# A change to a kernel

A Trainium2 kernel in raw Bass. Each change is traced through the code before it is run; then its result is given, and at the end why.

## The inputs

From the reference program:

~~~python
D_MODEL = 1024
BATCH = 1
SEQ = 256
DEPTH = 1
CHUNK = 64
N_META = 16
Q_BLOCK = 128
EPS = 1e-6
GLA_HEADS = 4
GLA_DK = 64
GLA_DV = 128
GLA_GATE_RANK = 16
GLA_TAU = 16.0
GLA_QK = GLA_HEADS * GLA_DK
GLA_VW = GLA_HEADS * GLA_DV
MLA_HEADS = 4
MLA_Q_RANK = 256
MLA_KV_RANK = 128
MLA_NOPE = 128
MLA_ROPE = 64
MLA_V = 128
MLA_OUT = MLA_HEADS * MLA_V
ROPE_BASE = 10000.0
D_MIX = GLA_VW + MLA_OUT
IN_WIDTHS = (GLA_QK, GLA_QK, GLA_VW, GLA_VW, GLA_GATE_RANK, MLA_Q_RANK, MLA_KV_RANK, MLA_ROPE)
D_IN = sum(IN_WIDTHS)
N_GROUPS = 8
EXPERTS_PER_GROUP = 8
N_EXPERTS = N_GROUPS * EXPERTS_PER_GROUP
TOP_K = 2
D_EXPERT = 512
MOE_BLOCK = 128
DEPTH_2 = 2
N_MEM = 256
N_MIXERS = 2
D_MIX_2 = D_MODEL
XA_HEADS = 4
XA_HEAD_DIM = D_MODEL // 16
D_XA = XA_HEADS * XA_HEAD_DIM
D_TOK = D_MIX_2 - D_XA
CONV_WIDTH = 3
ML_HEADS = 4
ML_HEAD_DIM = D_TOK // ML_HEADS
ML_CHUNK = 64
QK_CONV_WIDTH = 4
D_FF = 256 * int(math.ceil(8 * D_MODEL / 3 / 256))
LN_EPS = 1e-5
def setup_inputs(seed=0):
    out = dict(first_inputs(seed))
    for name, value in second_inputs(seed + 1).items():
        if name != "x":
            out[name + "_2"] = value
    return out
def setup_inputs(seed=0):
    import zlib
    import numpy as np
    out = dict(_drawn_inputs(seed))
    spreads = {}
    factors = {'gla_out_norm': 17.936,
     'mla_q_norm': 5.203,
     'mla_kv_norm': 6.314,
     'router_group_b': 33.719,
     'router_expert_b': 21.985,
     'head_norm_g_2': 29.938,
     'gla_b_a': 3.688,
     'ffn_norm': 7.242}
    for name, (base, spread) in spreads.items():
        noise = np.random.default_rng([zlib.crc32(name.encode()), seed]).standard_normal(out[name].shape)
        drawn = base * np.exp(spread * noise) if base else spread * noise
        out[name] = __import__('jax').numpy.asarray(drawn.astype(out[name].dtype))
    for name, factor in factors.items():
        out[name] = (out[name] * factor).astype(out[name].dtype)
    return out
~~~

## The kernel

This version passes the check below. Parts that the changes do not touch are left out, as marked.

~~~python
import numpy as np
from contextlib import ExitStack
import concourse.bass as bass
from concourse import mybir
F32 = mybir.dt.float32
I32 = mybir.dt.int32
ALU = mybir.AluOpType
ACT = mybir.ActivationFunctionType
AX = mybir.AxisListType
P = 128
D = 1024
KD = D // P
S = 256
TT = S // P
META = 16
# ... lines 16 to 21 left out
GH, DK, DV = 4, 64, 128
RANK, TAU = 16, 16.0
MH, NOPE, ROPE, MV = 4, 128, 64, 128
QR, KVR = 256, 128
C_Q, C_K, C_V, C_R = 0, 256, 512, 1024
C_A, C_QL, C_KV, C_KR = 1536, 1552, 1808, 1936
# ... lines 28 to 33 stand in the diff
RANKS = S // SLOT
OVER_BLOCKS = ASSIGN // (SLOT + 1)
OVER_QUADS = -(-OVER_BLOCKS // QUAD)
OVER_AT = QUADS // 2
SLOTS = 8
XCHUNKS = 3 * NE
# ... lines 40 to 42 left out
HH, HD = 4, 192
# ... lines 44 to 48 left out
class Chain:
    def __init__(self, sem):
        self.sem, self.n = sem, 0
    def __call__(self, eng, ins):
        self.n += 1
        ins.then_inc(self.sem, 1)
        eng.wait_ge(self.sem, self.n)
    def mark(self, ins):
        self.n += 1
        ins.then_inc(self.sem, 1)
# ... lines 59 to 64 left out
def mid(ap, n):
    return ap.unsqueeze(2).broadcast_to([ap.shape[0], ap.shape[1], n])
def rep(ap, n):
    return ap.unsqueeze(1).broadcast_to([ap.shape[0], n, ap.shape[1]])
# ... lines 69 to 89 left out
class Front:
    def __init__(self, K, M, E, Y):
        self.K, self.M, self.E, self.Y, self.nc, self.ps, self.dram = K, M, E, Y, K.nc, K.ps, K.dram
        sem = K.sem
        self.ld = {n: sem("f_ld_" + n) for n in ("x0", "x1", "meta", "small", "params", "a", "lat", "k", "q", "v", "r", "out", "mem", "kv")}
        self.made, self.shown, self.masked = sem("f_made"), sem("f_shown"), sem("f_masked")
        self.turned, self.proj, self.gla, self.mla, self.mem, self.route = (
            sem("f_" + n) for n in ("turned", "proj", "gla", "mla", "mem", "route"))
        self.a_norm, self.a_proj, self.a_gla, self.a_mla, self.a_mem, self.a_route = (
            sem("f_a_" + n) for n in ("norm", "proj", "gla", "mla", "mem", "route"))
        self.v_u, self.v_ut, self.v_gla, self.v_mla, self.v_route = (sem("f_v_" + n) for n in ("u", "ut", "gla", "mla", "route"))
    def sync(self, sp):
        K, M, Y, ld, dram = self.K, self.M, self.Y, self.ld, self.dram
# ... lines 103 to 142 left out
        for c in range(SLOTS):
# ... lines 144 to 147 left out
            if c == 6:
                sp.wait_ge(self.v_route, V_ROUTE["gexp"])
# ... lines 150 to 155 left out
    def tensor(self, pe):
        K, M, Y, ps, ld = self.K, self.M, self.Y, self.ps, self.ld
# ... lines 158 to 348 left out
        for t in range(TT):
            pe.wait_ge(self.v_route, V_ROUTE["u0"] + t)
# ... lines 351 to 354 left out
        for t in range(TT):
            pe.wait_ge(self.v_route, V_ROUTE["ut0"] + t)
# ... lines 357 to 360 left out
        pe.wait_ge(self.v_route, V_ROUTE["hot"])
# ... lines 362 to 365 left out
        pe.matmul(ps[:, 5, 2 * NE:3 * NE], K.ones[:, :], M.hot[:, 1, :], start=False, stop=True).then_inc(self.route, 1)
# ... lines 367 to 369 left out
        Y, ps = self.Y, self.ps
# ... lines 371 to 380 left out
    def blocks(self, pe):
        K, M, ps = self.K, self.M, self.ps
        pe.wait_ge(self.v_route, V_ROUTE["cmp"])
        pe.matmul(ps[0:1, 7, 0:OVER_QUADS * QUAD], K.ones[0:NE, 0:1], M.cmp[:, :], start=True, stop=True).then_inc(self.route, 1)
    def scalar(self, a):
        K, M, Y, ps, ld, dram = self.K, self.M, self.Y, self.ps, self.ld, self.dram
        def copy(dst, src, sem, **kw):
            a.activation(dst, src, ACT.Copy, **kw).then_inc(sem, 1)
# ... lines 389 to 490 left out
        for t in range(TT):
            a.wait_ge(self.v_route, V_ROUTE["h0"] + t)
# ... lines 493 to 497 left out
        a.wait_ge(self.v_route, V_ROUTE["gexp"])
        a.activation(M.ge8[:, :, :], M.ge8[:, :, :], ACT.Exp).then_inc(self.a_route, 1)
        a.wait_ge(self.v_route, V_ROUTE["dexp"])
# ... lines 501 to 507 left out
        K, ps = self.K, self.ps
# ... lines 509 to 515 left out
    def vector(self, v):
        K, M, ps, ld = self.K, self.M, self.ps, self.ld
# ... lines 518 to 532 left out
        for t in range(TT):
            for b in range(2):
                v.wait_ge(self.turned, 2 * t + b + 1)
                v.tensor_tensor(M.uT[:, 4 * b:4 * b + 4, META + t * P:META + (t + 1) * P], natural(t, b),
                                mid(M.mixg[:, 4 * b:4 * b + 4], P), ALU.mult).then_inc(self.v_ut, 1)
        v.wait_ge(self.turned, 5)
        v.tensor_tensor(M.uT[:, :, 0:META], ps[:, 4, 0:KD * META].rearrange("p (k n) -> p k n", k=KD),
                        mid(M.mixg[:, :], META), ALU.mult).then_inc(self.v_ut, 1)
        x, e, l, b = M.gx, M.ge, M.gl, M.gb
        v.wait_ge(self.proj, PROJ["gate"])
# ... lines 543 to 623 left out
        for t in range(TT):
            v.wait_ge(self.route, ROUTE["h0"] + t)
            v.tensor_tensor(K.h[:, t, :], K.h[:, t, :], ps[:, 4 + 2 * t:6 + 2 * t, :].rearrange("p b n -> p (b n)"),
                            ALU.add).then_inc(self.v_route, 1)
        for t in range(TT):
            v.wait_ge(self.a_route, t + 1)
            c(v.reciprocal(M.rs[:, t:t + 1], M.rs[:, t:t + 1]))
            v.tensor_scalar(K.u[:, t, :].rearrange("p (k n) -> p k n", k=KD), K.h[:, t, :].rearrange("p (n k) -> p k n", k=KD),
                            M.rs[:, t:t + 1], None, ALU.mult).then_inc(self.v_route, 1)
        for t in range(TT):
# ... lines 634 to 638 left out
            i.then_inc(self.v_route, 1)
# ... lines 640 to 644 left out
        v.tensor_tensor(M.ge8[:, :, :], gl, G8(M.t0[:, :], NG), ALU.subtract).then_inc(self.v_route, 1)
# ... lines 646 to 651 left out
        for t in range(TT):
            c(v.tensor_tensor(M.e64[:, t, :].rearrange("p (g e) -> p g e", g=NG), M.lg[:, t, NG:NG + NE].rearrange("p (g e) -> p g e", g=NG),
                              mid(M.gh[:, t, :], EG), ALU.mult))
        c(v.tensor_reduce(M.sel[:, :, :], M.e64[:, :, :].rearrange("p t (g e) -> p t e g", g=NG), AX.X, ALU.add))
        c(v.tensor_reduce(M.m1[:, :], M.sel[:, :, :], AX.X, ALU.max))
        first_hot(M.h1[:, :, :], M.sel[:, :, :], M.m1[:, :])
        c(v.scalar_tensor_tensor(out=M.sel[:, :, :], in0=M.h1[:, :, :], scalar=-BIG, in1=M.sel[:, :, :], op0=ALU.mult, op1=ALU.add))
        c(v.tensor_reduce(M.m2[:, :], M.sel[:, :, :], AX.X, ALU.max))
        v.tensor_tensor(M.ee[:, :], M.m2[:, :], M.m1[:, :], ALU.subtract).then_inc(self.v_route, 1)
        first_hot(M.h2[:, :, :], M.sel[:, :, :], M.m2[:, :])
        for t in range(TT):
            for dst, one in ((M.x1, M.h1), (M.x2, M.h2)):
                i = v.tensor_tensor(dst[:, t, :].rearrange("p (g e) -> p g e", g=NG), mid(M.gh[:, t, :], EG), rep(one[:, t, :], NG), ALU.mult)
        c(i)
        v.tensor_tensor(M.hot[:, :, :], M.x1[:, :, :], M.x2[:, :, :], ALU.add).then_inc(self.v_route, 1)
        v.wait_ge(self.a_route, 4)
        c(v.tensor_reduce(M.gp[:, :], M.ge8[:, :, :], AX.X, ALU.add))
        c(v.tensor_scalar(M.t0[:, :], M.ee[:, :], 1.0, None, ALU.add))
        c(v.tensor_tensor(M.t0[:, :], M.t0[:, :], M.gp[:, :], ALU.mult))
        c(v.reciprocal(K.gate[:, 0, :], M.t0[:, :]))
        c(v.tensor_tensor(K.gate[:, 1, :], K.gate[:, 0, :], M.ee[:, :], ALU.mult))
# ... lines 673 to 697 stand in the diff
        v.tensor_scalar(M.cmp[:, :], K.iota[0:NE, 0:OVER_QUADS * QUAD], M.ecol[:, 0:1], None, ALU.is_ge).then_inc(self.v_route, 1)
# ... lines 699 to 706 stand in the diff
        g.affine_select(out=K.ident[:, :], in_=K.ident[:, :], compare_op=ALU.not_equal, fill=1.0, base=0, pattern=[[-1, P]],
                        channel_multiplier=1).then_inc(self.made, 1)
        g.wait_ge(self.made, 1)
        K.pc(g, g.memset(M.inv128[:, :], 1.0 / 128))
        K.pc(g, g.memset(M.inv256[:, :], 1.0 / 256))
        K.pc(g, g.memset(M.krz[ROPE:P, 0, :], 0.0))
# ... lines 713 to 722 left out
        K.pc(g, g.affine_select(out=K.earlier[:, :], in_=K.ones[:, :], compare_op=ALU.is_gt, fill=0.0, base=0, pattern=[[1, P]],
                                channel_multiplier=-1))
        K.pc(g, g.iota(K.iota_i[:, :], [[1, P]], base=0, channel_multiplier=0))
        K.pc(g, g.tensor_copy(K.iota[:, :], K.iota_i[:, :]))
        g.tensor_scalar(K.iotaq[:, :], K.iota[:, 0:QUADS], float(P), None, ALU.mult).then_inc(self.made, 1)
# ... lines 728 to 739 left out
        g.tensor_tensor(M.rg[:, :, :], M.rg[:, :, :], mid(M.gg[:, :], S), ALU.mult).then_inc(self.masked, 1)
        g.wait_ge(self.masked, 3)
        g.wait_ge(self.mla, MLA["s0"])
        K.pc(g, g.iota(M.i8i[:, :, :], [[0, TT], [1, EG]], base=-EG, channel_multiplier=0))
        K.pc(g, g.tensor_copy(M.i8[:, :, :], M.i8i[:, :, :]))
        K.pc(g, g.iota(M.i32i[:, :, :], [[0, NE], [SLOT, RANKS]], base=0, channel_multiplier=0))
        K.pc(g, g.tensor_copy(M.i32[:, :, :], M.i32i[:, :, :]))
        K.pc(g, g.iota(M.e32i[:, :], [[SLOT, NE]], base=0, channel_multiplier=0))
        K.pc(g, g.tensor_copy(M.e32[:, :], M.e32i[:, :]))
        g.tensor_scalar(M.off[:, :], M.e32[:, :], -1.0, float((NE - 1) * SLOT), ALU.mult, ALU.add).then_inc(self.masked, 1)
class Experts:
    def __init__(self, K, E, N, X, front):
        sem = K.sem
        self.front = front
        self.K, self.E, self.N, self.X, self.nc, self.ps = K, E, N, X, K.nc, K.ps
        self.spent = sem("e_spent")
# ... lines 756 to 761 stand in the diff
         self.o_h_mm, self.o_h_out, self.o_y, self.o_c_mm, self.o_chain, self.o_reuse, self.o_summed) = (
            sem("o_" + n) for n in ("gate_mm", "up_mm", "done", "select", "x_mm", "x_out", "mix_out", "gate", "hid", "h_mm", "h_out",
                                    "y", "c_mm", "chain", "reuse", "summed"))
    def over(self, eng):
        n = OVER_QUADS * QUAD
        eng.wait_ge(self.front.v_route, V_ROUTE["table"])
        return eng.value_load(self.K.table[0:1, n:n + 1], min_val=0, max_val=OVER_BLOCKS)
    def sync(self, sp):
        K, E = self.K, self.E
        src = [K.dram["expert_w_" + kind][0].rearrange("e (p k) n -> e p (k n)", p=P) for kind in ("gate", "up", "down")]
        for c in range(SLOTS, XCHUNKS):
            if c == 3 * QUAD * OVER_AT:
                used = self.over(sp)
                with sp.Fori(0, OVER_QUADS) as q:
                    with sp.If(used > q * QUAD):
                        ex = [sp.value_load(K.table[0:1, bass.ds(q * QUAD + j, 1)], min_val=0, max_val=NE - 1) for j in range(QUAD)]
                        sp.wait_ge(self.spent, c)
# ... lines 779 to 786 left out
            sp.wait_ge(self.spent, c - SLOTS + 1)
            dst = E.W[:, c % SLOTS, :]
            if c >= XCHUNKS - QUAD:
                dst = dst.rearrange("p (e n) -> p e n", e=QUAD)
            sp.dma_start(dst, expert_chunk(K, c)).then_inc(E.arrived[c % SLOTS], 16)
    def tensor(self, pe):
        K, E, N, ps = self.K, self.E, self.N, self.ps
        def gather():
            for k in range(KD):
                for t in range(TT):
                    i = pe.matmul(ps[:, 4 + k // 4, (k % 4) * P:(k % 4 + 1) * P], K.u[:, t, k * P:(k + 1) * P], E.pick[:, t, :],
                                  start=(t == 0), stop=(t == TT - 1))
            return i
        def turn_mix():
# ... lines 801 to 808 stand in the diff
            return i
        def out_of(slot0):
            for f in range(4):
                for c in range(2):
                    for j in range(QUAD):
                        i = pe.matmul(ps[SLOT * j:SLOT * (j + 1), 2 + c, :], E.hT[:, f, SLOT * j:SLOT * (j + 1)],
                                      E.W[:, slot0 + j, f * D + c * 512:f * D + (c + 1) * 512], start=(f == 0), stop=(f == 3))
            return i
        def out_of_slices(c0):
            for f in range(4):
                wait_chunk(c0 + f)
                for c in range(2):
                    for j in range(QUAD):
                        i = pe.matmul(ps[SLOT * j:SLOT * (j + 1), 2 + c, :], E.hT[:, f, SLOT * j:SLOT * (j + 1)],
                                      E.W[:, (c0 + f) % SLOTS, j * D + c * 512:j * D + (c + 1) * 512], start=(f == 0), stop=(f == 3))
                i.then_inc(self.spent, 1)
# ... lines 825 to 831 left out
            return i
        def pick(q):
            pe.wait_ge(self.select, q + 1)
            if q >= 2:
                pe.wait_ge(self.summed, TT * (q - 1))
# ... lines 837 to 842 stand in the diff
        def wait_four(c):
# ... lines 844 to 862 stand in the diff
                pe.transpose(ps[:, 7, 104:170], N.cqr[:, :], K.ident[0:66, 0:66]).then_inc(self.ln_mm, 1)
            wait_four(at + QUAD)
            into(1, (at + QUAD) % SLOTS, q % 2).then_inc(self.spent, QUAD)
            pe.wait_ge(self.hid, q + 1)
            turn_hid().then_inc(self.h_mm, 1)
            pe.wait_ge(self.h_out, q + 1)
            if q < QUADS - 1:
                wait_four(at + 2 * QUAD)
                out_of((at + 2 * QUAD) % SLOTS).then_inc(self.spent, QUAD)
            else:
                out_of_slices(at + 2 * QUAD)
            if q == 0:
                pe.wait_ge(self.ln_out, 1)
            pe.wait_ge(self.y_out, q + 1)
            pe.wait_ge(self.mix_out, min(q + 2, QUADS))
            if q in (1, 2):
                pe.wait_ge(self.front.a_mem, 4 + q)
            combine(q % 2, 0).then_inc(self.c_mm, 1)
            if q < QUADS - 1:
                pe.wait_ge(self.x_out, 2 * q + 4)
            combine(q % 2, 1).then_inc(self.c_mm, 1)
            if q == OVER_AT - 1:
                x = q % 2
                used = self.over(pe)
                with pe.Fori(0, OVER_QUADS) as o:
                    with pe.If(used > o * QUAD):
# ... lines 889 to 893 left out
                        into(0, 0, x).then_inc(self.o_gate_mm, 1)
                        pe.wait_ge(self.o_arrived[1], o * 64 + 64)
                        into(1, QUAD, x).then_inc(self.o_up_mm, 1)
# ... lines 897 to 904 left out
    def scalar(self, a):
        K, E, N, ps, dram = self.K, self.E, self.N, self.ps, self.K.dram
        def mix_copy(x):
            return a.activation(E.mixT[:, x, :, :], ps[:, 6, 0:TT * P].rearrange("p (t n) -> p t n", t=TT), ACT.Copy)
        def mix_out(q):
            a.wait_ge(self.mix_mm, q + 1)
            mix_copy(q % 2).then_inc(self.mix_out, 1)
        mix_out(0)
        a.dma_start(N.lnr[0:8, :], dram["final_norm"].rearrange("(k p) -> k p", p=P)).then_inc(self.ld_ln, 16)
        a.dma_start(N.lnr[8:56, :], dram["ln_g_2"].rearrange("l i (k p) -> (l i k) p", p=P)).then_inc(self.ld_ln, 16)
        a.dma_start(N.lnr[56:104, :], dram["ln_b_2"].rearrange("l i (k p) -> (l i k) p", p=P)).then_inc(self.ld_ln, 16)
        a.dma_start(N.cqr[0:18, :], dram["conv_w_2"][0].rearrange("j (i p) -> (j i) p", p=P)).then_inc(self.ld_ln, 16)
        a.dma_start(N.cqr[18:66, :], dram["qk_conv_w_2"][0].rearrange("j (i p) -> (j i) p", p=P)).then_inc(self.ld_ln, 16)
        for q in range(QUADS):
            at = 3 * QUAD * q
            a.wait_ge(self.spent, at + QUAD)
            a.activation(E.act[:, :], ps[:, 0, :], ACT.Silu).then_inc(self.gate_out, 1)
            if q < QUADS - 1:
                mix_out(q + 1)
            if q in (1, 2):
                self.front.late_memory_out(a, q)
            if q == 3:
                a.dma_start(N.g[:, :], dram["final_norm"].partition_broadcast(P)).then_inc(self.ld_rows, 16)
            if q == 0:
                a.wait_ge(self.ln_mm, 1)
                a.activation(N.lnT[:, :], ps[:, 7, 0:170], ACT.Copy).then_inc(self.ln_out, 1)
            a.wait_ge(self.h_mm, q + 1)
            a.activation(E.hT[:, :, :], ps[:, 0, :].rearrange("p (f n) -> p f n", f=4), ACT.Copy).then_inc(self.h_out, 1)
            if q == QUADS - 1:
                a.activation(N.warm[:, :], K.eps[:, 3:4], ACT.Sqrt)
            a.wait_ge(self.spent, at + 3 * QUAD)
            a.activation(E.y[:, :], ps[:, 2:4, :].rearrange("p b n -> p (b n)"), ACT.Copy).then_inc(self.y_out, 1)
            if q == OVER_AT - 1:
                x = q % 2
                used = self.over(a)
                with a.Fori(0, OVER_QUADS) as o:
# ... lines 941 to 950 left out
    def vector(self, v, early_sums):
        K, E, N, ps = self.K, self.E, self.N, self.ps
        def hots(slot):
            for t in range(TT):
                for n in range(2):
                    v.tensor_scalar(E.one[:, n, t, :], K.iota[:, :], slot(n, t), K.gate[:, n, t:t + 1], ALU.is_equal, ALU.mult)
                    i = v.tensor_scalar(E.one[:, 2 + n, t, :], K.iota[:, :], slot(n, t), None, ALU.is_equal)
            return i
        def blend():
            v.tensor_tensor(E.mix[:, :, :], E.one[:, 0, :, :], E.one[:, 1, :, :], ALU.add)
            return v.tensor_tensor(E.pick[:, :, :], E.one[:, 2, :, :], E.one[:, 3, :, :], ALU.add)
        def gathered(x, b):
            return v.tensor_tensor(E.xT[:, x, 4 * b:4 * b + 4, :], ps[:, 4 + b, :].rearrange("p (k n) -> p k n", k=4),
                                   mid(E.fng[:, 4 * b:4 * b + 4], P), ALU.mult)
# ... lines 965 to 987 stand in the diff
            if q < QUADS - 2 and q != OVER_AT - 1:
                choose(q + 2)
            if q == QUADS - 1:
                early_sums()
            for t in range(TT):
                v.wait_ge(self.c_mm, TT * q + t + 1)
                added(t).then_inc(self.summed, 1)
            if q == OVER_AT - 1:
                x = q % 2
                used = self.over(v)
                with v.Fori(0, OVER_QUADS) as o:
                    with v.If(used > o * QUAD):
                        v.wait_ge(self.mix_mm, q + 2)
                        hots(lambda n, t: K.slot[:, n, t:t + 1]).then_inc(self.o_chain, 1)
                        v.wait_ge(self.o_chain, o * 2 + 1)
                        v.tensor_scalar(K.slot[:, :, :], K.slot[:, :, :], float(-P), None, ALU.add)
                        blend().then_inc(self.o_select, 1)
# ... lines 1005 to 1035 left out
def whole(K, M, E, N, X, Y, out):
    nc, ps, sem, dram, h = K.nc, K.ps, K.sem, K.dram, K.h
    names = ("spent", "used", "sum", "post", "hsum", "tx", "lone", "kept", "act", "hid", "bank", "mv", "root", "zn", "turned", "xt_v", "xt_a", "rows", "sumsq", "stored",
             "ld_lstm")
    s = {n: sem("s_" + n) for n in names}
    arrived = [sem(f"s_arrived{n}") for n in range(RING)]
    xs = {n: sem("x_" + n) for n in ("qx", "xs_mm", "xmax", "xp", "xt_mm", "xt_out", "xo_mm", "xo_out", "xy_mm", "xy_out")}
    cs = {n: sem("c_" + n) for n in ("gate", "pad", "b")}
    ls = {n: sem("l_" + n) for n in ("gates", "na", "lf", "em_in", "em", "row", "pad", "conv", "silu", "va", "og", "bc_mm", "col_mm",
                                     "col", "wt", "masked", "sc_mm", "pt", "num_mm", "hv", "hroot", "ogg", "y", "y_mm", "y_out")}
    front = Front(K, M, E, Y)
# ... lines 1047 to 1057 left out
    E, QE = CW - 1, QW - 1
# ... lines 1059 to 1070 left out
    with nc.Block() as block:
        @block.sync
        def _(sp):
            def load(i, dst, src):
                if i >= RING:
                    sp.wait_ge(s["spent"], i - RING + 1)
                elif i == 0:
                    sp.wait_ge(moe.spent, XCHUNKS - QUAD)
# ... lines 1079 to 1108 left out
        def _(pe):
# ... lines 1110 to 1121 left out
            def ffn(n, j):
                at, t0, t1 = AT_FFN[n], slice(0, P), slice(P, S)
                def product(c, p):
                    bank, lo = GU[p]
                    bank += 4 if c % 2 == 0 else 0
                    for which in range(2):
# ... lines 1128 to 1139 left out
                        if p == 4:
                            mm.then_inc(s["spent"], 1)
# ... lines 1142 to 1148 left out
                def mixed(c):
# ... lines 1150 to 1152 left out
                def down(c, p):
# ... lines 1154 to 1159 left out
                    if p == 4:
                        mm.then_inc(s["spent"], 1)
# ... lines 1162 to 1199 left out
            def group(i, bank):
# ... lines 1201 to 1205 left out
                mm.then_inc(s["spent"], 1)
# ... lines 1207 to 1234 left out
            def out_project(at, tail):
                for t in range(TT):
                    for m in range(2):
                        for n, kk in enumerate(OUT_K):
# ... lines 1239 to 1245 left out
                            if t == 1 and m == 1:
                                mm.then_inc(s["spent"], 1)
                        if 2 * t + m < 3:
                            mm.then_inc(s["bank"], 1)
            def conv():
# ... lines 1251 to 1260 left out
                pe.wait_ge(cs["gate"], 1)
# ... lines 1262 to 1265 left out
                pe.wait_ge(cs["gate"], 2)
# ... lines 1267 to 1270 left out
                pe.wait_ge(cs["gate"], 3)
# ... lines 1272 to 1278 left out
            def lstm():
# ... lines 1280 to 1310 left out
                def token_group(i, bank):
# ... lines 1312 to 1316 left out
                    mm.then_inc(s["spent"], 1)
# ... lines 1318 to 1325 left out
                PART = [(0, 1, 0), (2, 1, 64), (3, 4, 0), (5, 4, 64)]
# ... lines 1327 to 1329 left out
                for st in range(TT):
                    for hh in range(HH):
                        o = ps[:, 4 + hh // 2, (hh % 2) * S:(hh % 2 + 1) * S] if st == 0 else ps[:, 6, hh * P:(hh + 1) * P]
                        A, B, lo = PART[hh]
# ... lines 1334 to 1376 left out
        def _(a):
# ... lines 1378 to 1435 left out
            def conv():
                def gate(g):
                    a.wait_ge(s["spent"], AT_CONV + 2 * g + 2)
                    a.activation(X.cg[:, 2 * g:2 * g + 2, :], ps[:, (1 + 2 * g) % 4, :].rearrange("p (j t) -> p j t", j=2),
                                 ACT.Copy).then_inc(cs["gate"], 1)
# ... lines 1441 to 1448 left out
            def lstm():
# ... lines 1450 to 1469 left out
                for n in range(3):
                    a.wait_ge(s["spent"], AT_LSTM + 11 + n)
# ... lines 1472 to 1478 left out
            for t in range(TT):
                a.wait_ge(moe.summed, TT * (QUADS - 1) + t + 1)
# ... lines 1481 to 1491 left out
        def _(v):
            c = lambda i: K.vc(v, i)
            def sums(j, t, scale, last):
                for m in range(2):
                    if 2 * t + m < 3:
                        v.wait_ge(s["bank"], BANK_AT[j] + 2 * t + m + 1)
                    else:
                        v.wait_ge(s["spent"], last)
# ... lines 1500 to 1503 left out
            def scaled(j, t):
                v.wait_ge(s["root"], TT * (j - 1) + t + 1)
                c(v.reciprocal(N.root[:, t:t + 1], N.root[:, t:t + 1]))
                for m in range(2):
                    hm = h[:, t, m * 512:(m + 1) * 512]
                    v.tensor_scalar(hm, hm, N.mv[:, t, 0:1], N.root[:, t:t + 1], ALU.subtract, ALU.mult).then_inc(s["zn"], 1)
# ... lines 1510 to 1538 left out
            def merged(n, j, scale, last):
                add = lambda t, m, x: K.vc.mark(v.scalar_tensor_tensor(out=h[:, t, m * 512:(m + 1) * 512], in0=x, scalar=scale,
                                                                       in1=h[:, t, m * 512:(m + 1) * 512], op0=ALU.mult, op1=ALU.add))
                after = lambda n: v.wait_ge(K.vc.sem, n)
# ... lines 1543 to 1573 left out
                v.wait_ge(s["spent"], last)
# ... lines 1575 to 1586 left out
            def weight_sums(n, x):
                i, before = AT_FFN[n] + x, sum_before(n, x)
                if before:
# ... lines 1590 to 1592 left out
                    else:
                        v.wait_ge(s["spent"], AT_FFN[m] + y + 1)
                wait_chunk(v, i)
                o = N.sums[:, sum_slot(n, x), :, :]
                if x < 2 * NFC:
                    o, w = o.rearrange("p j (k f) -> p j k f", k=4), w8(i)
                    a11, a12, a21, a22 = w[:, 0:4, 0:P], w[:, 4:8, 0:P], w[:, 0:4, P:FC], w[:, 4:8, P:FC]
                    first = K.vc.mark(v.tensor_tensor(o[:, 0], a21, a22, ALU.add))
                    v.tensor_tensor(o[:, 2], a11, a21, ALU.subtract)
                    v.wait_ge(K.vc.sem, first)
                    c(v.tensor_tensor(o[:, 1], o[:, 0], a11, ALU.subtract))
                    v.tensor_tensor(o[:, 3], a12, o[:, 1], ALU.subtract).then_inc(s["sum"], 1)
                else:
                    w = w2(i)
                    b11, b12, b21, b22 = w[:, 0, 0:512], w[:, 0, 512:D], w[:, 1, 0:512], w[:, 1, 512:D]
                    first = K.vc.mark(v.tensor_tensor(o[:, 0], b12, b11, ALU.subtract))
                    v.tensor_tensor(o[:, 2], b22, b12, ALU.subtract)
                    v.wait_ge(K.vc.sem, first)
                    c(v.tensor_tensor(o[:, 1], b22, o[:, 0], ALU.subtract))
                    v.tensor_tensor(o[:, 3], b21, o[:, 1], ALU.subtract).then_inc(s["sum"], 1)
            def token_sums(n, j):
# ... lines 1614 to 1616 left out
                first = K.vc.mark(v.tensor_tensor(N.xs[:, 0], b12, b11, ALU.subtract))
                v.tensor_tensor(N.xs[:, 2], b22, b12, ALU.subtract)
                v.wait_ge(K.vc.sem, first)
                c(v.tensor_tensor(N.xs[:, 1], b22, N.xs[:, 0], ALU.subtract))
                v.tensor_tensor(N.xs[:, 3], b21, N.xs[:, 1], ALU.subtract).then_inc(s["tx"], 1)
            def ffn(n, j):
                at = AT_FFN[n]
                def post(cc):
                    v.wait_ge(s["spent"], at + 2 * cc + 2)
# ... lines 1626 to 1635 left out
                    one = N.p1[:, cc % 2, :, :]
                    u2 = K.vc.mark(v.tensor_tensor(u(0), one, prod(6), ALU.add))
                    v.tensor_tensor(o(0, 0), one, prod(2), ALU.add)
                    v.wait_ge(K.vc.sem, u2)
                    u3 = K.vc.mark(v.tensor_tensor(u(1), u(0), prod(7), ALU.add))
                    u4 = K.vc.mark(v.tensor_tensor(u(2), u(0), prod(5), ALU.add))
                    v.wait_ge(K.vc.sem, u3)
                    v.tensor_tensor(o(1, 1), u(1), prod(5), ALU.add)
                    v.wait_ge(K.vc.sem, u4)
# ... lines 1645 to 1649 left out
                def hidden_sums(cc):
                    v.wait_ge(s["hid"], NFC * n + cc + 1)
                    if cc >= 4:
                        v.wait_ge(s["spent"], at + 2 * NFC + cc - 3)
                    o, x = N.hs[:, cc % 4], N.hT[:, cc]
                    first = K.vc.mark(v.tensor_tensor(o[:, 0], x[:, 1], x[:, 3], ALU.add))
                    v.tensor_tensor(o[:, 2], x[:, 0], x[:, 1], ALU.subtract)
                    v.wait_ge(K.vc.sem, first)
                    c(v.tensor_tensor(o[:, 1], o[:, 0], x[:, 0], ALU.subtract))
                    v.tensor_tensor(o[:, 3], x[:, 2], o[:, 1], ALU.subtract).then_inc(s["hsum"], 1)
# ... lines 1660 to 1679 left out
            def queries(layer, bank, at):
                v.wait_ge(s["spent"], at + 1)
# ... lines 1682 to 1688 left out
            def attended(layer):
# ... lines 1690 to 1692 left out
                v.tensor_tensor(X.xo[:, :, :].rearrange("p t (h e) -> p (t h) e", h=XH),
                                ps[:, 4, :].rearrange("p (n e) -> p n e", e=XD), mid(X.xsum[:, :], XD), ALU.mult).then_inc(xs["xo_out"], 1)
# ... lines 1695 to 1697 left out
            def conv():
# ... lines 1699 to 1702 left out
                def product(g):
                    v.wait_ge(cs["gate"], g + 1)
                    v.wait_ge(s["spent"], at + 2 * g + 3)
# ... lines 1706 to 1713 left out
                def gated(g):
                    v.wait_ge(s["spent"], at + 8 + g)
# ... lines 1716 to 1729 left out
            def lstm():
# ... lines 1731 to 1742 left out
                def padded(g):
                    v.wait_ge(s["spent"], at + 2 + g)
# ... lines 1745 to 1755 left out
                def values(n):
                    v.wait_ge(s["spent"], at + 8 + n)
                    for t in range(TT):
                        lo = n * FC
                        while lo < (n + 1) * FC:
                            hh, off = divmod(lo, HD)
# ... lines 1762 to 1827 left out
            def early_sums():
                v.wait_ge(moe.spent, XCHUNKS - QUAD + 1)
# ... lines 1830 to 1859 left out
def place(nc, into, prefix, at, end, **shapes):
    for name, (shape, dt) in shapes.items():
        into.tiles[name] = nc.alloc_sbuf_tensor_at(prefix + name, list(shape), dt, offset=at)
        at += -(-int(np.prod(shape[1:])) * 4 // 32) * 32
        assert at <= end, (name, at - end)
    return at
def f(*shape):
    return (shape, F32)
def network(nc, dram, out):
    K = Kit()
    K.nc, K.dram = nc, dram
    with ExitStack() as ctx:
        K.sem = lambda name: ctx.enter_context(nc.semaphore(name))
        K.vc, K.ac, K.pc = Chain(K.sem("v_chain")), Chain(K.sem("a_chain")), Chain(K.sem("p_chain"))
        K.ps = ctx.enter_context(nc.psum_tensor("banks", [P, 8, 512], F32))
        base = -(-nc.sbuf_base // 32) * 32
        size = (nc.sbuf_usable_end - base) // 128 * 128
        ctx.enter_context(nc.sbuf_tensor("arena", [P, size // 4], F32))
        end = base + size
        c0 = place(nc, K, "c_", base, end, ident=f(P, P), ones=f(P, P), earlier=f(P, P), iota=f(P, P), iota_i=((P, P), I32), eps=f(P, 4),
                   iotaq=f(P, QUADS), h=f(P, TT, D), ones4=f(HH, S))
        c1 = place(nc, K, "c_", c0, end, memk=f(64, 2, XH, NM))
        at = place(nc, K, "c_", c1, end, memv=f(P, 2, TT, XH * XD))
        N, E, M, X, Y = Kit(), Kit(), Kit(), Kit(), Kit()
        at = place(nc, N, "n_", at, end, lnT=f(P, 170), stats=f(P, TT, 2, 6), mv=f(P, TT, 2), root=f(P, TT), ss=f(P, TT), warm=f(P, 1))
        at = place(nc, K, "k_", at, end, gate=f(P, 2, TT), slot=f(P, 2, TT), slotq=f(P, QUADS, 2 * TT),
                   table=((1, OVER_QUADS * QUAD + 1), I32))
        work = place(nc, E, "e_", at, end, fng=f(P, KD))
        A = end - SLOTS * 16384
# ... lines 1889 to 1892 left out
        E.arrived = [K.sem(f"e_arrived{n}") for n in range(SLOTS)]
        M.fng = E.fng
# ... lines 1895 to 1913 left out
        w2 = place(nc, M, "w_", w1, A, vM=f(P, GH * DV), kem=f(P, 2, 4, 2 * META))
        w3 = place(nc, M, "w_", w2, A, wqr=f(P, 2, MH, ROPE), wqs=f(P, 2, MH, ROPE), wkvb=f(P, 1024), cos=f(P, L), sin=f(P, L), qlT=f(P, 2, S),
                   kvT=f(P, L))
        w4 = place(nc, M, "w_", w3, A, wr=f(P, KD, NG + NE), br=f(P, NG + NE))
        k0 = max(w4, low + 31 * 1024)
        w4 = place(nc, M, "w_", k0, A, ke=f(P, 2, L), krz=f(P, 2, L))
        w5 = place(nc, M, "w_", w4, A, wa2=f(RANK, GH * DK), late=f(1, P), inv128=f(P, P), inv256=f(P, P),
                   mixg=f(P, KD), ba=f(P, 2), gg=f(P, GH), qg=f(P, 2), kvg=f(P, 1), ss=f(P, TT), rs=f(P, TT), ssM=f(META, 1), rsM=f(META, 1),
                   dec=f(P, 2, NCH + 1), mx=f(P, TT * MH), rsum=f(P, TT * MH), warm=f(P, 1))
        place(nc, Y, "y_", w5, A, memT=f(P, KD, NM))
        place(nc, Y, "y_", w5 - 12288, w5, wk11=f(P, KD, P), wv1=f(P, KD, 256))
        place(nc, M, "q_", low, w0, rT=f(P, KD, S))
        place(nc, M, "q_", w0, w1, rg=f(P, GH, S))
        place(nc, M, "p_", k0, w4, rk=f(P, L), rq=f(P, S))
        place(nc, M, "q_", k0, w4, junk2=f(P, D))
        place(nc, M, "p_", w5, A, rtq=f(P, 2, S))
        place(nc, M, "r_", w2, w3, lg=f(P, TT, NG + NE), t0=f(P, TT), t1=f(P, TT), ge8=f(P, TT, NG), tmp8=f(P, TT, EG),
              gh=f(P, TT, NG), gp=f(P, TT), e64=f(P, TT, NE), sel=f(P, TT, EG), m1=f(P, TT), m2=f(P, TT), h1=f(P, TT, EG),
# ... lines 1932 to 1938 stand in the diff
        n1 = place(nc, E, "e_", n1, w5 - 12288, y=f(P, D))
        place(nc, N, "n_", A - 4096, A, g=f(P, D))
        n1 = place(nc, X, "x_", low, A, b=f(P, D))
        place(nc, X, "x_", work, low, xT=f(P, KD, S))
        xe = place(nc, X, "x_", n1, A - 4096, mixT=f(P, KD, S), qx=f(XD, XH, S), xo=f(P, TT, XH * XD),
              og=f(P, TT, TOK), room=f(P, 10, P), xmx=f(P, TT * XH), xsum=f(P, TT * XH), wgate=f(P, KD, 2 * HH), bg=f(HH, 2), hg=f(P, TOK))
        place(nc, X, "x_", xe, A - 4096, fx=f(HH, S), fe=f(HH, S),
              ar=f(HH, S), Mr=f(HH, S), em=f(HH, S), col=f(P, 16), den=f(P, TT * HH, 1), hst=f(P, 8, 6), hmv=f(P, 8, 2), hrs=f(P, 8))
        place(nc, X, "x_", n1, A - 4096, act=f(P, 2, 4, P), cb=f(P, 2, 4, 2, P), us=f(P, 3, 2, P), xs=f(P, 4, 4, P), p1=f(P, 2, 2, P))
        place(nc, X, "x_", xe, A - 4096, hs=f(P, 4, 4, P))
        place(nc, X, "x_", n1 + 4096, A - 4096, ud=f(P, 3, 512), pd=f(P, 512))
# ... lines 1950 to 1952 left out
        N.xT, N.b, N.act, N.hT, N.cb, N.us, N.xs, N.ud, N.sums, N.hs, N.p1, N.pd = X.xT, X.b, X.act, X.hT, X.cb, X.us, X.xs, X.ud, X.sums, X.hs, X.p1, X.pd
        X.hh = X.pad[:, :, :].rearrange("p i t -> p (i t)")[:, 0:TT * TOK].rearrange("p (t n) -> p t n", t=TT)
        X.cg = X.wt[:, :, :, :].rearrange("p a b t -> p (a b) t")[:, 0:6, :]
        N.junk = E.one[:, :, :, :].rearrange("p n t k -> p (n t k)")
# ... lines 1957 to 1962 left out
def rotary_tables():
    pos = np.concatenate([META + np.arange(S), np.arange(META)]).astype(np.float32)
# ... lines 1965 to 1968 left out
def kernel(**inputs):
# ... lines 1970 to 1974 left out
    dram = {name: nc.dram_tensor("in_" + name, a.shape, mybir.dt.from_np(a.dtype), kind="ExternalInput").ap()
# ... lines 1976 to 1980 left out
~~~

## The check

Each version is built for the chip and then run in the instruction-level simulator with its race detector on. The run must end, and the outputs must be finite and agree with the reference within bounds. A version can fail by a data race, a semaphore race, a deadlock, NaN or inf, wrong values, a read of memory that it has not written, or a refusal by the build. The simulator fills memory that was never written with NaN and refuses most reads of bytes that still belong to an earlier tile.

## Change 1, to the kernel above

~~~diff
--- before.py
+++ after.py
@@ -28,6 +28,7 @@
 D_IN = 2000
 NG, EG, NE, DE = 8, 8, 64, 512
 SLOT = 32
+FAR = 65536.0
 QUAD = P // SLOT
 ASSIGN = S * 2
 QUADS = NE // QUAD
@@ -673,25 +674,34 @@
         v.wait_ge(self.route, ROUTE["rank"])
         rank = ps[:, 5, 0:2 * NE].rearrange("p (t e) -> p t e", t=TT)
         v.tensor_tensor(M.pos[:, :, :], rank, rep(M.e32[:, :], TT), ALU.add)
+        v.tensor_scalar(M.hot[:, :, :], rank, float(SLOT), FAR, ALU.is_ge, ALU.mult)
         c(v.tensor_copy(M.cnt[:, :], ps[:, 5, 2 * NE:3 * NE]))
+        c(v.tensor_tensor(M.e64[:, :, :], M.pos[:, :, :], M.hot[:, :, :], ALU.add))
+        self.marked(v, M.e64, M.first)
+        c(v.tensor_tensor(K.slotq[:, :, :], rep(M.first[:, :, :].rearrange("p n t -> p (n t)"), QUADS), mid(K.iotaq[:, :], 2 * TT),
+                          ALU.subtract))
+    def marked(self, v, pos, slot):
+        K, M = self.K, self.M
+        at = [M.gtm[:, 0:2 * TT * NE // (RANKS - 1) + 1, :].rearrange("p e r -> p (e r)")[:, n * TT * NE:(n + 1) * TT * NE]
+              .rearrange("p (t e) -> p t e", t=TT) for n in range(2)]
+        for n, mark in enumerate((M.x1, M.x2)):
+            i = v.tensor_tensor(at[n], mark[:, :, :], pos[:, :, :], ALU.mult)
+        K.vc(v, i)
+        for n in range(2):
+            i = v.tensor_reduce(slot[:, n, :], at[n], AX.X, ALU.add)
+        K.vc(v, i)
+    def bounds(self, v):
+        K, M, ps = self.K, self.M, self.ps
+        c = lambda i: K.vc(v, i)
         c(v.tensor_tensor(M.gtm[:, :, :], mid(M.cnt[:, :], RANKS - 1), M.i32[:, :, 1:RANKS], ALU.is_gt))
         c(v.tensor_reduce(M.nb[:, :], M.gtm[:, :, :], AX.X, ALU.add))
         c(v.tensor_tensor_scan(M.ends[:, :], K.ones[:, 0:NE], M.nb[:, :], 0.0, ALU.mult, ALU.add))
         c(v.tensor_tensor(M.nb[:, :], M.ends[:, :], M.nb[:, :], ALU.subtract))
+        v.tensor_copy(K.table[:, OVER_QUADS * QUAD:OVER_QUADS * QUAD + 1], M.ends[0:1, NE - 1:NE])
         c(v.scalar_tensor_tensor(out=M.nb[:, :], in0=M.nb[:, :], scalar=float(SLOT), in1=M.off[:, :], op0=ALU.mult, op1=ALU.add))
-        c(v.scalar_tensor_tensor(out=M.e64[:, :, :], in0=rank, scalar=float(SLOT), in1=rep(M.nb[:, :], TT), op0=ALU.is_ge, op1=ALU.mult))
+        c(v.scalar_tensor_tensor(out=M.e64[:, :, :], in0=M.hot[:, :, :], scalar=1.0 / FAR, in1=rep(M.nb[:, :], TT), op0=ALU.mult, op1=ALU.mult))
         c(v.tensor_tensor(M.pos[:, :, :], M.pos[:, :, :], M.e64[:, :, :], ALU.add))
-        for n, mark in ((0, M.x1), (1, M.x2)):
-            i = v.tensor_tensor(mark[:, :, :], mark[:, :, :], M.pos[:, :, :], ALU.mult)
-        c(i)
-        for n, mark in ((0, M.x1), (1, M.x2)):
-            i = v.tensor_reduce(K.slot[:, n, :], mark[:, :, :], AX.X, ALU.add)
-        c(i)
-        c(v.tensor_tensor(K.slotq[:, :, :], rep(K.slot[:, :, :].rearrange("p n t -> p (n t)"), QUADS), mid(K.iotaq[:, :], 2 * TT),
-                          ALU.subtract))
-    def bounds(self, v):
-        K, M, ps = self.K, self.M, self.ps
-        c = lambda i: K.vc(v, i)
+        self.marked(v, M.pos, K.slot)
         c(v.tensor_scalar(K.slot[:, :, :], K.slot[:, :, :], float(-NE * SLOT), None, ALU.add))
         c(v.tensor_tensor(M.e64[0:NE, 0, :], M.ends[0:NE, :], K.ident[0:NE, 0:NE], ALU.mult))
         c(v.tensor_reduce(M.ecol[:, :], M.e64[0:NE, 0, :], AX.X, ALU.add))
@@ -699,8 +709,7 @@
     def table(self, v):
         K, M, ps = self.K, self.M, self.ps
         v.wait_ge(self.route, ROUTE["be"])
-        v.tensor_scalar(K.table[:, 0:OVER_QUADS * QUAD], ps[0:1, 7, 0:OVER_QUADS * QUAD], float(NE - 1), None, ALU.min)
-        v.tensor_copy(K.table[:, OVER_QUADS * QUAD:OVER_QUADS * QUAD + 1], M.ends[0:1, NE - 1:NE]).then_inc(self.v_route, 1)
+        v.tensor_scalar(K.table[:, 0:OVER_QUADS * QUAD], ps[0:1, 7, 0:OVER_QUADS * QUAD], float(NE - 1), None, ALU.min).then_inc(self.v_route, 1)
     def gpsimd(self, g):
         K, M = self.K, self.M
         K.pc(g, g.memset(K.ident[:, :], 0.0))
@@ -756,6 +765,7 @@
         (self.select, self.x_mm, self.x_out, self.mix_mm, self.mix_out, self.gate_out, self.hid, self.h_mm, self.h_out, self.y_out,
          self.c_mm, self.summed) = (sem("e_" + n) for n in ("select", "x_mm", "x_out", "mix_mm", "mix_out", "gate_out", "hid", "h_mm",
                                                             "h_out", "y_out", "c_mm", "summed"))
+        self.mixed = sem("e_mixed")
         self.ld_ln, self.ln_mm, self.ln_out, self.ld_rows = sem("e_ld_ln"), sem("e_ln_mm"), sem("e_ln_out"), sem("e_ld_rows")
         self.o_arrived = [sem("o_arrived0"), sem("o_arrived1")]
         (self.o_gate_mm, self.o_up_mm, self.o_done, self.o_select, self.o_x_mm, self.o_x_out, self.o_mix_out, self.o_gate, self.o_hid,
@@ -801,8 +811,10 @@
             for t in range(TT):
                 i = pe.transpose(ps[:, 6, t * P:(t + 1) * P], E.mix[:, t, :], K.ident[:, :])
             return i
-        def into(b, slot0, x):
+        def into(b, slot0, x, ready=None):
             for k in range(KD):
+                if ready and k % 4 == 0:
+                    pe.wait_ge(self.x_out, ready + k // 4)
                 for j in range(QUAD):
                     i = pe.matmul(ps[SLOT * j:SLOT * (j + 1), b, :], E.xT[:, x, k, SLOT * j:SLOT * (j + 1)],
                                   E.W[:, slot0 + j, k * DE:(k + 1) * DE], start=(k == 0), stop=(k == KD - 1))
@@ -837,6 +849,7 @@
             gather().then_inc(self.x_mm, 1)
             if q:
                 pe.wait_ge(self.mix_out, q)
+            pe.wait_ge(self.mixed, q + 1)
             turn_mix().then_inc(self.mix_mm, 1)
         def wait_chunk(c):
             pe.wait_ge(E.arrived[c % SLOTS], 16 * (c // SLOTS + 1))
@@ -844,19 +857,19 @@
             for n in range(QUAD):
                 wait_chunk(c + n)
         pick(0)
-        self.front.blocks(pe)
         for q in range(QUADS):
             at = 3 * QUAD * q
-            pe.wait_ge(self.x_out, 2 * q + 2)
             if q == 0:
                 pe.wait_ge(self.mix_out, 1)
             wait_four(at)
-            into(0, at % SLOTS, q % 2).then_inc(self.spent, QUAD)
+            into(0, at % SLOTS, q % 2, 2 * q + 1).then_inc(self.spent, QUAD)
             if q < QUADS - 1:
                 pick(q + 1)
             if q in (1, 2):
                 self.front.late_memory(pe, q)
             if q == 0:
+                self.front.blocks(pe)
+            if q == 4:
                 pe.wait_ge(self.ld_ln, 80)
                 pe.wait_ge(self.front.v_route, V_ROUTE["table"])
                 pe.transpose(ps[:, 7, 0:104], N.lnr[:, :], K.ident[0:104, 0:104])
@@ -871,7 +884,7 @@
                 out_of((at + 2 * QUAD) % SLOTS).then_inc(self.spent, QUAD)
             else:
                 out_of_slices(at + 2 * QUAD)
-            if q == 0:
+            if q == 4:
                 pe.wait_ge(self.ln_out, 1)
             pe.wait_ge(self.y_out, q + 1)
             pe.wait_ge(self.mix_out, min(q + 2, QUADS))
@@ -910,11 +923,6 @@
             a.wait_ge(self.mix_mm, q + 1)
             mix_copy(q % 2).then_inc(self.mix_out, 1)
         mix_out(0)
-        a.dma_start(N.lnr[0:8, :], dram["final_norm"].rearrange("(k p) -> k p", p=P)).then_inc(self.ld_ln, 16)
-        a.dma_start(N.lnr[8:56, :], dram["ln_g_2"].rearrange("l i (k p) -> (l i k) p", p=P)).then_inc(self.ld_ln, 16)
-        a.dma_start(N.lnr[56:104, :], dram["ln_b_2"].rearrange("l i (k p) -> (l i k) p", p=P)).then_inc(self.ld_ln, 16)
-        a.dma_start(N.cqr[0:18, :], dram["conv_w_2"][0].rearrange("j (i p) -> (j i) p", p=P)).then_inc(self.ld_ln, 16)
-        a.dma_start(N.cqr[18:66, :], dram["qk_conv_w_2"][0].rearrange("j (i p) -> (j i) p", p=P)).then_inc(self.ld_ln, 16)
         for q in range(QUADS):
             at = 3 * QUAD * q
             a.wait_ge(self.spent, at + QUAD)
@@ -924,8 +932,13 @@
             if q in (1, 2):
                 self.front.late_memory_out(a, q)
             if q == 3:
+                a.dma_start(N.lnr[0:8, :], dram["final_norm"].rearrange("(k p) -> k p", p=P)).then_inc(self.ld_ln, 16)
+                a.dma_start(N.lnr[8:56, :], dram["ln_g_2"].rearrange("l i (k p) -> (l i k) p", p=P)).then_inc(self.ld_ln, 16)
+                a.dma_start(N.lnr[56:104, :], dram["ln_b_2"].rearrange("l i (k p) -> (l i k) p", p=P)).then_inc(self.ld_ln, 16)
+                a.dma_start(N.cqr[0:18, :], dram["conv_w_2"][0].rearrange("j (i p) -> (j i) p", p=P)).then_inc(self.ld_ln, 16)
+                a.dma_start(N.cqr[18:66, :], dram["qk_conv_w_2"][0].rearrange("j (i p) -> (j i) p", p=P)).then_inc(self.ld_ln, 16)
                 a.dma_start(N.g[:, :], dram["final_norm"].partition_broadcast(P)).then_inc(self.ld_rows, 16)
-            if q == 0:
+            if q == 4:
                 a.wait_ge(self.ln_mm, 1)
                 a.activation(N.lnT[:, :], ps[:, 7, 0:170], ACT.Copy).then_inc(self.ln_out, 1)
             a.wait_ge(self.h_mm, q + 1)
@@ -965,23 +978,37 @@
         def added(t):
             return v.tensor_tensor(K.h[:, t, :], K.h[:, t, :], ps[:, 6 - 2 * t:8 - 2 * t, :].rearrange("p b n -> p (b n)"), ALU.add)
         def choose(q):
-            K.vc(v, hots(lambda n, t: K.slotq[:, q, 2 * n + t:2 * n + t + 1]))
+            slot = lambda n, t: K.slotq[:, q, 2 * n + t:2 * n + t + 1]
+            for t in range(TT):
+                i = v.tensor_scalar(E.one[:, 2, t, :], K.iota[:, :], slot(0, t), None, ALU.is_equal)
+            K.vc(v, i)
+            if q:
+                v.wait_ge(self.x_mm, q)
+            for t in range(TT):
+                i = v.scalar_tensor_tensor(out=E.pick[:, t, :], in0=K.iota[:, :], scalar=slot(1, t), in1=E.one[:, 2, t, :],
+                                           op0=ALU.is_equal, op1=ALU.add)
+            i.then_inc(self.select, 1)
+            for t in range(TT):
+                for n in range(2):
+                    i = v.tensor_scalar(E.one[:, n, t, :], K.iota[:, :], slot(n, t), K.gate[:, n, t:t + 1], ALU.is_equal, ALU.mult)
+            K.vc(v, i)
             if q:
                 v.wait_ge(self.mix_mm, q)
-            blend().then_inc(self.select, 1)
+            v.tensor_tensor(E.mix[:, :, :], E.one[:, 0, :, :], E.one[:, 1, :, :], ALU.add).then_inc(self.mixed, 1)
         def x_out(q):
             v.wait_ge(self.x_mm, q + 1)
             for b in range(2):
                 gathered(q % 2, b).then_inc(self.x_out, 1)
         choose(0)
+        x_out(0)
+        choose(1)
         self.front.bounds(v)
-        x_out(0)
-        self.front.table(v)
-        choose(1)
         for q in range(QUADS):
             at = 3 * QUAD * q
             if q < QUADS - 1:
                 x_out(q + 1)
+            if q == 0:
+                self.front.table(v)
             v.wait_ge(self.gate_out, q + 1)
             v.wait_ge(self.spent, at + 2 * QUAD)
             v.tensor_tensor(E.hid[:, :], E.act[:, :], ps[:, 1, :], ALU.mult).then_inc(self.hid, 1)
@@ -1932,10 +1959,10 @@
               h2=f(P, TT, EG), ee=f(P, TT), x1=f(P, TT, NE), x2=f(P, TT, NE), hot=f(P, TT, NE), cnt=f(P, NE),
               gtm=f(P, NE, RANKS - 1), nb=f(P, NE), ends=f(P, NE), ecol=f(NE, 1), cmp=f(NE, OVER_QUADS * QUAD), pos=f(P, TT, NE),
               i8=f(P, TT, EG), i8i=((P, TT, EG), I32), i32=f(P, NE, RANKS), i32i=((P, NE, RANKS), I32), e32i=((P, NE), I32),
-              e32=f(P, NE), off=f(P, NE))
+              e32=f(P, NE), off=f(P, NE), first=f(P, 2, TT))
         n1 = place(nc, E, "e_", low, A, one=f(P, 4, TT, P), pick=f(P, TT, P), mix=f(P, TT, P), mixT=f(P, 2, TT, P), act=f(P, DE),
                    xT=f(P, 2, KD, P), hid=f(P, DE), hT=f(P, 4, P))
-        place(nc, N, "n_", n1, A, lnr=f(104, P), cqr=f(66, P))
+        place(nc, N, "n_", w5 - 12288, w5, lnr=f(104, P), cqr=f(66, P))
         n1 = place(nc, E, "e_", n1, w5 - 12288, y=f(P, D))
         place(nc, N, "n_", A - 4096, A, g=f(P, D))
         n1 = place(nc, X, "x_", low, A, b=f(P, D))
~~~

### Trace

Step 1. Hunks in order.
- FAR = 65536.0 is new.
- Route tail: M.hot is rewritten with the overflow flag. M.e64 and M.first feed K.slotq. `marked` uses M.gtm as scratch. `bounds` now does the overflow arithmetic, K.slot, and column 16 of K.table.
- `table` keeps only the min.
- A new semaphore is self.mixed.
- `into` can wait on x_out per half.
- `pick` waits mixed.
- `blocks` moves into q == 0, and the lnr/cqr transposes (bank 7) move to q == 4.
- On ACT the five ld_ln loads go to q == 3 and the copy to lnT goes to q == 4.
- `choose` is split into select and mixed.
- `bounds` follows x_out(0) and choose(1), and `table` moves into q == 0.
- M.first is added, and lnr/cqr move to w5 - 12288.

Step 2. Numbers: RANKS = 8, OVER_BLOCKS = 512 // 33 = 15, OVER_QUADS = 4, QUADS = 16, OVER_AT = 8. In `marked`, 2*2*64 // 7 + 1 = 37 rows of 7 give 259 elements. The slices 0:128 and 128:256 fit and each becomes (2, 64). Both products are written in full before the reduces read them, with K.vc between. The output slot[:, n, :] is [P, 2].

Step 3. Is overwriting M.hot safe? Its PE readers end at the matmul carrying `.then_inc(self.route, 1)`, and the vector has passed ROUTE["rank"]. Matmuls complete in order. M.pos and M.hot are unchained, but the chained cnt copy follows them on strict-FIFO VectorE. The e64 add comes after that wait.

Step 4. Values. For rank < 32, e64 = pos, so slotq is as before. For rank >= 32 the slot exceeds 65536, and after subtracting at most 15*128 it matches no iota in 0..127. Previously it was pushed to at least 2048, which also matched none. In bounds, hot/FAR is exactly 0 or 1, times nb, which equals the old is_ge product. x1 and x2 are no longer scaled in place, so the second `marked` sees clean marks. K.slot then drops by 2048 as before. All numbers are exact in fp32.

Step 5. Bank 5: gather writes banks 4 and 5 after select 1. The rank and cnt reads are all done by then, and bounds does not touch PSUM.

Step 6. choose by hand.
- q = 0: one[2] for both t, chain wait, then pick = (iota == slot1) + one[2], select = 1. one[0] and one[1], chain wait, mix, mixed = 1.
- q = 1: x_mm >= 1 covers gather(0)'s reads of E.pick. mix_mm >= 1 covers turn_mix(0)'s reads of E.mix.
- q = 9, after the overflow loop: x_mm >= 9 and mix_mm >= 9 were reached by pick(8) in q = 7. The lines after the loop body are left out. The earlier version rewrote pick and mix at that place too.
PE waits select q+1 before gather and mixed q+1 before turn_mix. Each choose raises each semaphore once, so the counts agree through 16. The pick operand form (SBUF tensor, [P, 1] pointer scalar, SBUF tensor) is legal on VectorE, and the printed code uses scalar_tensor_tensor already.

Step 7. Halved waits: into(0) at q waits x_out 2q+1 at k = 0 and 2q+2 at k = 4. `gathered` for b = 0 writes k 0..3 and for b = 1 writes k 4..7, matching. pick(q+1) follows the whole of into, so gather(q+1) cannot overwrite banks 4 and 5 while x_out(q) reads. Between the two halved waits PE writes only bank 0, so the vector read of bank 5 does not meet it.

Step 8. Can q = 0 lock? Vector: choose(0), x_out(0) on x_mm 1, choose(1) on mix_mm 1 (both from pick(0)), then bounds raises cmp. PE: into(0), pick(1) with select and mixed at 2, then blocks on cmp. Vector: x_out(1) on x_mm 2, then table on "be". No wait refers backwards. ACT needs spent 4 and mix_mm 2, then h_mm 1 and spent 12.

Step 9. Bank 7 at q = 0: the next writer is combine(0), after `pe.wait_ge(self.hid, q + 1)`. hid 1 follows table(v) on the vector, so its read is done. At q = 4, the last reader is added(0) of q = 3. pick(5) waits summed >= TT*4 = 8, which covers it. After the transposes, `pe.wait_ge(self.ln_out, 1)` holds combine until ACT has read. ACT issued ld_ln at q = 3 (5 * 16 = 80), so PE's wait is met. M.cmp is read by blocks before the first E.y write, which needs spent 12.

Step 10. Does E.xT, now written before bounds, cover the r_ tiles? From low: one 4096, pick 1024, mix 1024, mixT 2048, act 2048, so xT is 10240..18432, and hid and hT end at 22528. w2 is in unseen lines, but rT (8192), rg (4096) and vM+kem (3072) give w2 >= low+15360. The old lnr/cqr lay at low+22528..23552 and loaded after mix_out(0), unordered with bounds. In r_, the tiles bounds reads or writes run from e64 at 864 to off at 11360. The dead stretch i32i through e32 is 8544..11104. Fitting old lnr inside it would need w2 <= low+13984, which is excluded. So w2 >= low+22688 for the old version to be clean, above hT's end. xT, act and the rest are clear of r_.

Step 11. Space of r_: 576+32+32+64+64+64+32+512+64+32+32+64+64+32+512+512+512+256+1792+256+256+32+64+512+64+64+2048+2048+256+256+256 = 11360, plus first 32 = 11392. w3 - w2 = 2048+2048+4096+1088+1088+2048+1088 = 13504. It fits.

Step 12. The new lnr place: w4 = w2+16096; if that is above low+31744, k0 = w4, and with w5 = k0+4352+3008, w5-12288 = w2+11168. lnr and cqr take 1024 bytes there, over wk11 and, in that case, over off and first.
- off and first: their last reads are in bounds or earlier. ACT at q = 3 has passed spent 40, which needs select 4, given after bounds.
- wk11: the named late users are late_memory at q = 1, 2, before PE's later spent increments. Spent 40 covers them.
- E.y is bounded by `w5 - 12288`.
X tiles overlap later. The visible early starts wait moe.spent >= 188, past the q = 4 transposes.

If k0 = w4, wk11 itself overlaps off (11104..11360) and now first. When it loads is in left-out sync lines. For off to survive before, the load had to follow bounds' read. Front's own signals after that read include cmp, be and table. All still follow off's and first's reads. A Front load does not use Experts' signals directly, because Front keeps no reference to Experts; this part rests on unseen lines.

Step 14. K.table column 16 comes from M.ends after the scan's chain wait, and is complete before V_ROUTE["table"]. Increment totals on route and v_route are unchanged. lnT is first written at q = 4 instead of q = 0, and no printed line reads it before then; late_memory is not shown.

Step 15. Weighing: no printed line yields a fault. The riskiest access is lnr's DMA over wk11, closed by `a.wait_ge(self.spent, at + QUAD)` at q = 3. Next is the early E.xT write, closed by the placement bound. What remains is the unseen wk11 load time and any hidden early lnT reader. The forecast is a pass, with a data race as the likeliest alternative.

Verdict before the run: it passes the check (chance of passing: 86 in 100).

### Result

The version passed the check.

## Why change 1 passed

A near version failed with a data race:

~~~text
RaceCondition: Single-core race (core 0)
READ(r_i32_184) without proper synchronization with prior op WRITE(n_lnr_198) that updates e_ld_ln to 16, but this READ only waited on e_ld_ln >= 0. The prior op is SDMA packets on HWDGE queue of Activation (qActDynamicHW) engines 0,1,2,3,4,5,6,7 (#7 on engine 0).
Prior Instruction I-8129 : ACT DMACopy out=[dt.float32@n_lnr_198_set:[[128, 8], [1, 128]]] in=[dt.float32@in_final_norm_set:[[128, 8], [1, 128]]] queue=qActDynamicHW mode=Copy oob_is_err=True cce_op=AluOpType.bypass single_packet=False ant_dge_precooked=True  update:S[e_ld_ln]+=16
[cut]
~~~

From that version to this one (the hunks that bear on the fault; 2 others are left out):

~~~diff
--- before.py
+++ after.py
@@ -923,9 +924,4 @@
             mix_copy(q % 2).then_inc(self.mix_out, 1)
         mix_out(0)
-        a.dma_start(N.lnr[0:8, :], dram["final_norm"].rearrange("(k p) -> k p", p=P)).then_inc(self.ld_ln, 16)
-        a.dma_start(N.lnr[8:56, :], dram["ln_g_2"].rearrange("l i (k p) -> (l i k) p", p=P)).then_inc(self.ld_ln, 16)
-        a.dma_start(N.lnr[56:104, :], dram["ln_b_2"].rearrange("l i (k p) -> (l i k) p", p=P)).then_inc(self.ld_ln, 16)
-        a.dma_start(N.cqr[0:18, :], dram["conv_w_2"][0].rearrange("j (i p) -> (j i) p", p=P)).then_inc(self.ld_ln, 16)
-        a.dma_start(N.cqr[18:66, :], dram["qk_conv_w_2"][0].rearrange("j (i p) -> (j i) p", p=P)).then_inc(self.ld_ln, 16)
         for q in range(QUADS):
             at = 3 * QUAD * q
@@ -937,6 +933,11 @@
                 self.front.late_memory_out(a, q)
             if q == 3:
+                a.dma_start(N.lnr[0:8, :], dram["final_norm"].rearrange("(k p) -> k p", p=P)).then_inc(self.ld_ln, 16)
+                a.dma_start(N.lnr[8:56, :], dram["ln_g_2"].rearrange("l i (k p) -> (l i k) p", p=P)).then_inc(self.ld_ln, 16)
+                a.dma_start(N.lnr[56:104, :], dram["ln_b_2"].rearrange("l i (k p) -> (l i k) p", p=P)).then_inc(self.ld_ln, 16)
+                a.dma_start(N.cqr[0:18, :], dram["conv_w_2"][0].rearrange("j (i p) -> (j i) p", p=P)).then_inc(self.ld_ln, 16)
+                a.dma_start(N.cqr[18:66, :], dram["qk_conv_w_2"][0].rearrange("j (i p) -> (j i) p", p=P)).then_inc(self.ld_ln, 16)
                 a.dma_start(N.g[:, :], dram["final_norm"].partition_broadcast(P)).then_inc(self.ld_rows, 16)
-            if q == 0:
+            if q == 4:
                 a.wait_ge(self.ln_mm, 1)
                 a.activation(N.lnT[:, :], ps[:, 7, 0:170], ACT.Copy).then_inc(self.ln_out, 1)
@@ -1962,5 +1963,5 @@
         n1 = place(nc, E, "e_", low, A, one=f(P, 4, TT, P), pick=f(P, TT, P), mix=f(P, TT, P), mixT=f(P, 2, TT, P), act=f(P, DE),
                    xT=f(P, 2, KD, P), hid=f(P, DE), hT=f(P, 4, P))
-        place(nc, N, "n_", n1, A, lnr=f(104, P), cqr=f(66, P))
+        place(nc, N, "n_", w5 - 12288, w5, lnr=f(104, P), cqr=f(66, P))
         n1 = place(nc, E, "e_", n1, w5 - 12288, y=f(P, D))
         place(nc, N, "n_", A - 4096, A, g=f(P, D))
~~~

The easiest place to break is the `N.lnr` load, because this change moves the read of `M.i32` (`M.i32[:, :, 1:RANKS]`, for `M.gtm`) into `bounds`, after `choose(0)`, `x_out(0)` and `choose(1)`. In the passing kernel that read came before `choose(0)`. A load issued after `mix_out(0)` therefore followed it through select and `mix_mm`.

The near version kept the load there, gated only by `mix_mm` 1, which `choose(0)` alone lets happen. It also kept `lnr` at `n1`, which is low+22528. The message names WRITE(n_lnr) and READ(r_i32), with the read waiting on e_ld_ln >= 0: nothing orders the two.

This version issues the loads at `q == 3`, behind `a.wait_ge(self.spent, at + QUAD)`, which is 40. That count needs `x_out` 8, which the vector gives after `bounds`. The region moves too, to `w5 - 12288`. At `n1` it would share bytes with `E.y`, which is in use by then.

The early `E.xT` write holds because `x_out(0)` fills only buffer 0, low+10240..14336, below `w2`. Buffer 1 is filled by `x_out(1)`, after `bounds`. The deciding rule, that a DMA write and an engine read of shared bytes need proper synchronization (here through semaphore waits), comes from the message.

On a chip. No chip run of this version is shown, and a pass in the simulator leaves that open.

The trace in hindsight. The forecast was right. Step 12 decided it with the `spent` 40 wait.

Step 10 is false at "w2 >= low+22688". The old `bounds` did not read `M.i32`, so "unordered with bounds" proved nothing about it. The message shows i32 (w2+6496..8544) meeting lnr (low+22528..23040), so w2 lies between low+13984 and low+16544, and at least at low+15360 by step 10's own sum. "xT, act and the rest are clear of r_" is therefore false: xT buffer 1, `hid` and `hT` overlap it, and are ordered after the reads.

Step 12's "above low+31744" is unproved: w4 is at least low+31456. Step 15's "closed by the placement bound" falls with step 10.

Step 13's "had to follow bounds' read" makes a like slip: in the kernel above `M.off` was read in the route tail, before `choose(0)`, and the old `bounds` did not read it.

Steps 6, 13 and 14 touched left-out lines. The pass settles the wk11 and lnT doubts for the simulator.

To carry over. When a read moves later on its engine, list every buffer that shares its bytes and check that each writer's wait, DMA loads included, still implies the read; do not infer a placement from an older version's pass without checking which reads it ordered.
